# A change to a kernel

A Trainium2 kernel in Tile. Each change is traced through the code before it is run; then its result is given, and at the end why.

## The inputs

From the reference program:

~~~python
D_MODEL = 2048
BATCH = 1
SEQ = 256
DEPTH = 2
GRID_W = 64
CTX_LEN = 256
EXPAND = 2
D_INNER = EXPAND * D_MODEL
A_WIDTH = D_INNER // 2
H_A = 8
DV_A = A_WIDTH // H_A
DK_A = DV_A // 2
QK_WIDTH = H_A * DK_A
B_WIDTH = D_INNER - A_WIDTH
G_B = 8
GB_DIM = B_WIDTH // G_B
EVEN_IN = 2 * QK_WIDTH + 2 * A_WIDTH + 2 * B_WIDTH
C_WIDTH = D_INNER
ODD_IN = 4 * C_WIDTH
CONV_W = 3
CHUNK = 128
ROPE_BASE = 10000.0
EPS = 1e-6
N_EVEN = (DEPTH + 1) // 2
N_ODD = DEPTH // 2
kernel_name = "hybrid_retnet_fnet_shortconv_prefix_dit"
_drawn_inputs = setup_inputs
def setup_inputs(seed: int = 0) -> dict:
    key = jax.random.key(seed)
    ks = jax.random.split(key, 15)
    def nrm(k, shape, scale):
        return jax.random.normal(k, shape, jnp.float32) * scale
    base = jnp.asarray(np.log(-np.log1p(-2.0 ** (-5.0 - np.arange(H_A)))), jnp.float32)
    return {
        'x': nrm(ks[0], (BATCH, SEQ, D_MODEL), 1.0),
        'c': nrm(ks[1], (BATCH, D_MODEL), 1.0),
        'ctx': nrm(ks[2], (BATCH, CTX_LEN, D_MODEL), 1.0),
        'c_ctx': nrm(ks[3], (D_MODEL,), 1.0),
        'ada_w': nrm(ks[4], (DEPTH, D_MODEL, 3 * D_MODEL), 0.5 * D_MODEL ** -0.5),
        'ada_b': nrm(ks[5], (DEPTH, 3 * D_MODEL), 0.02),
        'norm_w': 1.0 + nrm(ks[6], (DEPTH, D_MODEL), 0.02),
        'ev_w_in': nrm(ks[7], (N_EVEN, D_MODEL, EVEN_IN), D_MODEL ** -0.5),
        'ret_decay_logit': base[None, None, :] + nrm(ks[8], (N_EVEN, 2, H_A), 0.1),
        'fno_w': nrm(ks[9], (N_EVEN, G_B, GB_DIM, GB_DIM), GB_DIM ** -0.5),
        'ev_w_out': nrm(ks[10], (N_EVEN, D_INNER, D_MODEL), D_INNER ** -0.5),
        'od_w_in': nrm(ks[11], (N_ODD, D_MODEL, ODD_IN), D_MODEL ** -0.5),
        'conv_w': nrm(ks[12], (N_ODD, CONV_W, C_WIDTH), CONV_W ** -0.5),
        'od_w_out': nrm(ks[13], (N_ODD, C_WIDTH, D_MODEL), C_WIDTH ** -0.5),
        'final_norm_w': 1.0 + nrm(ks[14], (D_MODEL,), 0.02),
    }
def setup_inputs(seed=0):
    import zlib
    import numpy as np
    out = dict(_drawn_inputs(seed))
    spreads = {}
    factors = {'norm_w': 4.967, 'final_norm_w': 2.785}
    for name, (base, spread) in spreads.items():
        noise = np.random.default_rng([zlib.crc32(name.encode()), seed]).standard_normal(out[name].shape)
        drawn = base * np.exp(spread * noise) if base else spread * noise
        out[name] = __import__('jax').numpy.asarray(drawn.astype(out[name].dtype))
    for name, factor in factors.items():
        out[name] = (out[name] * factor).astype(out[name].dtype)
    return out
~~~

## The kernel

This version passes the check below.

~~~python
from contextlib import ExitStack
import numpy as np
import concourse.bass as bass
from concourse import mybir
F32 = mybir.dt.float32
F32R = mybir.dt.float32r
AF = mybir.ActivationFunctionType
ALU = mybir.AluOpType
AX = mybir.AxisListType
D = 2048
T = 256
H = 8
DK = 128
P = 128
EPS = 1e-6
C_C, C_CC, C_AB0, C_NW0, C_ABG, C_NW1, C_FNW, C_LOG, C_CV = 0, 16, 32, 64, 80, 144, 160, 176, 192
N_COLS = 288
K_D, K_CK, K_SK, K_CQ, K_SQ, K_SEL = 0, 512, 768, 1024, 1280, 1536
N_CST = 1538
def body(tc, a, out):
    nc = tc.nc
    es = ExitStack()
    with es:
        const = es.enter_context(tc.tile_pool(name="const", bufs=1))
        acts = es.enter_context(tc.tile_pool(name="acts", bufs=1))
        wp = es.enter_context(tc.tile_pool(name="wp", bufs=3))
        pp = es.enter_context(tc.tile_pool(name="pp", bufs=3, space=bass.MemoryType.PSUM))
        ap = es.enter_context(tc.tile_pool(name="ap", bufs=2, space=bass.MemoryType.PSUM))
        def psum(name):
            return pp.tile([P, 2, 512], F32, tag="ps", name=name)
        def bank(name):
            return ap.tile([P, 512], F32, tag="bk", name=name)
        def act_tile(tag, name):
            return acts.tile([P, 2, 512], F32R, tag=tag, name=name)
        def mm(o, l, r, start, stop):
            nc.tensor.matmul(o, l, r, start=start, stop=stop, skip_group_check=True)
        def sub(o, x, hi):
            nc.vector.tensor_tensor(o, x, hi.bitcast(F32), op=ALU.subtract)
        def mul(o, x, y):
            nc.vector.tensor_tensor(o, x, y, op=ALU.mult)
        def add(o, x, y):
            nc.vector.tensor_tensor(o, x, y, op=ALU.add)
        cols = const.tile([P, N_COLS], F32, name="cols")
        nc.sync.dma_start(cols[:], a["cols"])
        ones = const.tile([P, P], F32, name="ones")
        nc.vector.memset(ones[:], 1.0)
        eps = const.tile([P, 1], F32, name="eps")
        nc.vector.memset(eps[:], EPS)
        gv = const.tile([P, 64], F32, name="gv")
        mods = const.tile([P, 64], F32, name="mods")
        lg = const.tile([P, 48], F32, name="lg")
        sc32 = const.tile([P, 16, 32], F32, name="sc32")
        def load_raw(src):
            raw = wp.tile([P, 2048], F32, tag="raw", name="raw")
            nc.sync.dma_start(raw[:], src)
            return raw
        def split_w(raw, spare=None):
            parts = []
            for pc in range(4):
                sl = raw[:, pc * 512:(pc + 1) * 512]
                if spare and pc == 3:
                    hi, lo = spare()
                else:
                    hi = wp.tile([P, 512], F32R, tag="whi", bufs=6, name="whi")
                    lo = wp.tile([P, 512], F32R, tag="wlo", bufs=6, name="wlo")
                nc.scalar.copy(hi[:], sl)
                sub(lo[:], sl, hi[:])
                parts.append((hi, lo))
            return parts
        tasks, stages = [], []
        turn = [0]
        def bg():
            turn[0] ^= 1
            if tasks and turn[0]:
                tasks.pop(0)()
        def hook():
            if stages:
                f = stages.pop(0)
                if f is not None:
                    f()
        def group_t(wd, i0, nkt, streams):
            ps = [psum("gT") for _ in streams]
            for kt in range(nkt):
                raw = load_raw(wd[i0 + kt])
                bg()
                for pc, (hi, lo) in enumerate(split_w(raw)):
                    for k2 in range(2):
                        kc = kt * 8 + pc * 2 + k2
                        fst, lst = kc == 0, kc == nkt * 8 - 1
                        for t, st in zip(ps, streams):
                            x = st[kc // 2]
                            for m in range(2):
                                c0 = k2 * 256 + m * 128
                                mm(t[:, m, :], hi[:, c0:c0 + 128], x[:, kc % 2, :], fst, False)
                                mm(t[:, m, 0:256], lo[:, c0:c0 + 128], x[:, kc % 2, 0:256], False, lst)
                    if pc % 2:
                        hook()
            return ps
        def group_n(wd, i0, streams):
            ps = [psum("gN") for _ in streams]
            for kt in range(4):
                raw = load_raw(wd[i0 + kt])
                bg()
                for pc, (hi, lo) in enumerate(split_w(raw)):
                    kc = kt * 4 + pc
                    fst, lst = kc == 0, kc == 15
                    for t, st in zip(ps, streams):
                        x = st[kc // 2]
                        for m in range(2):
                            xh = x[:, kc % 2, m * 128:m * 128 + 128]
                            xl = x[:, kc % 2, 256 + m * 128:256 + m * 128 + 128]
                            mm(t[:, m, :], xh, hi[:], fst, False)
                            mm(t[:, m, :], xl, hi[:], False, False)
                            mm(t[:, m, :], xh, lo[:], False, lst)
                    if pc % 2:
                        hook()
            return ps
        def lr(pool, t, name="t2", bufs=5):
            r = pool.tile([P, 2, 256], F32, tag="t2", bufs=5, name="lr_r")
            nc.scalar.copy(r[:], t[:, :, 256:512])
            s = pool.tile([P, 2, 256], F32, tag=name, bufs=bufs, name=name)
            add(s[:], t[:, :, 0:256], r[:])
            return s
        def rstd_bc(pool, ps_sum, n):
            r = pool.tile([P, 256], F32, tag="rstd", bufs=2, name="rstd")
            nc.scalar.activation(r[:], ps_sum, AF.Sqrt, bias=eps[:], scale=1.0 / n)
            nc.vector.reciprocal(r[:], r[:])
            return r
        def modulate(pool, dst, x, col, shift, rs):
            t = pool.tile([P, 256], F32, tag="modt", bufs=3, name="modt")
            nc.vector.scalar_tensor_tensor(t[:], x, col, rs[:], op0=ALU.mult, op1=ALU.mult)
            nc.scalar.activation(dst[:, 0:256], t[:], AF.Identity, bias=shift)
            nc.vector.scalar_tensor_tensor(dst[:, 256:512], t[:], shift, dst[:, 0:256].bitcast(F32),
                                           op0=ALU.add, op1=ALU.subtract)
        def split_act(dst, y):
            nc.scalar.copy(dst[:, :, 0:256], y)
            sub(dst[:, :, 256:512], y, dst[:, :, 0:256])
        hx = [act_tile(f"hx{e}", f"hx{e}") for e in range(8)]
        hc = [act_tile(f"c{e}", f"hc{e}") for e in range(8)]
        r_es = ExitStack()
        rp = r_es.enter_context(tc.tile_pool(name="ret", bufs=1))
        cst = rp.tile([P, N_CST], F32, name="cst")
        nc.sync.dma_start(cst[:], a["cst"])
        xT = [acts.tile([P, 4, 256], F32, tag=f"a{q}", name=f"xT{q}") for q in range(4)]
        cT = [acts.tile([P, 4, 256], F32, tag=f"a{4 + q}", name=f"cT{q}") for q in range(4)]
        def load_x(tiles, src):
            for q in range(4):
                nc.sync.dma_start(tiles[q][:], src[:, q * 4:q * 4 + 4, :])
        def load_ada(e):
            got = []
            for kq in range(4):
                src = a["ada0"][e * 4 + kq]
                if kq == 1:
                    raw = rp.tile([P, 2048], F32, tag="v", bufs=1, name="raw")
                    nc.sync.dma_start(raw[:], src)
                else:
                    raw = load_raw(src)
                got.append(raw)
            return got
        def norm_sums(tiles, rs, ps):
            acc = rp.tile([P, 4, 256], F32, tag="m4", bufs=2, name="nacc")
            for q in range(4):
                if q == 0:
                    nc.scalar.square(acc[:], tiles[q][:])
                    continue
                sq = rp.tile([P, 4, 256], F32, tag="m4", bufs=2, name="sq4")
                nc.scalar.square(sq[:], tiles[q][:])
                add(acc[:], acc[:], sq[:])
            add(acc[:, 0:2, :], acc[:, 0:2, :], acc[:, 2:4, :])
            for k in range(2):
                mm(ps[:, 0:256], ones[:], acc[:, k, :], k == 0, k == 1)
            nc.scalar.activation(rs[:], ps[:, 0:256], AF.Sqrt, bias=eps[:], scale=1.0 / D)
            nc.vector.reciprocal(rs[:], rs[:])
        scol = const.tile([P, 32], F32, name="scol")
        nc.scalar.activation(scol[:], cols[:, C_C:C_C + 32], AF.Silu)
        nc.vector.tensor_copy(sc32[:, :, 0:16], scol[:, 0:16].unsqueeze(2).to_broadcast([P, 16, 16]))
        nc.vector.tensor_copy(sc32[:, :, 16:32], scol[:, 16:32].unsqueeze(2).to_broadcast([P, 16, 16]))
        nc.vector.tensor_scalar(cols[:, C_AB0:C_AB0 + 16], cols[:, C_AB0:C_AB0 + 16], 1.0, None, op0=ALU.add)
        rs_x = rp.tile([P, 256], F32, tag="rstd", bufs=2, name="rs_x")
        rs_c = rp.tile([P, 256], F32, tag="rstd", bufs=2, name="rs_c")
        load_x(xT, a["xT"])
        pk, pvx, pvc = psum("pk"), psum("pvx"), psum("pvc")
        norm_sums(xT, rs_x, pvx[:, 0, :])
        gp, pq = bank("gemv"), bank("pq")
        def gemv(raw, kq):
            for t in range(4):
                mm(gp[32 * t:32 * t + 32, :], sc32[:, kq * 4 + t, :], raw[:, t * 512:t * 512 + 512], kq == 0, kq == 3)
        def gather():
            gs = rp.tile([P, 512], F32, tag="t2", bufs=5, name="gs")
            nc.vector.tensor_copy(gs[:], gp[:])
            return gs
        def modulation(e, gs):
            for n in range(4):
                mm(gp[:, 2 * n:2 * n + 2], gs[:, n * 128:n * 128 + 128], cst[:, K_SEL:K_SEL + 2], True, True)
            md = rp.tile([P, 4, 2], F32, tag="md", bufs=2, name="md")
            add(md[:, 0:2, :], gp[:, 0:4].rearrange("p (n s) -> p n s", s=2),
                cols[:, C_AB0 + 2 * e:C_AB0 + 2 * e + 2].unsqueeze(2).to_broadcast([P, 2, 2]))
            add(md[:, 2:4, :], gp[:, 4:8].rearrange("p (n s) -> p n s", s=2),
                cols[:, C_AB0 + 16 + 2 * e:C_AB0 + 18 + 2 * e].unsqueeze(2).to_broadcast([P, 2, 2]))
            mul(md[:, 0:2, :], md[:, 0:2, :],
                cols[:, C_NW0 + 2 * e:C_NW0 + 2 * e + 2].unsqueeze(2).to_broadcast([P, 2, 2]))
            return md
        def mod_stream(e, md, s):
            dst, src, rs = ((hx, xT, rs_x), (hc, cT, rs_c))[s]
            for k2 in range(2):
                kc = 2 * e + k2
                modulate(rp, dst[e][:, k2, :], src[kc // 4][:, kc % 4, :], md[:, k2, s:s + 1],
                         md[:, 2 + k2, s:s + 1], rs)
        def main_k(e, k2, w):
            hi, lo = w
            kc = 2 * e + k2
            for x, blocks in ((hx[e], kq_x), (hc[e], k_c)):
                xh, xl = x[:, k2, 0:256], x[:, k2, 256:512]
                for c0, t, m in blocks:
                    o = t[:, m * 256:m * 256 + 256]
                    mm(o, hi[:, c0:c0 + 128], xh, kc == 0 and m == 0, False)
                    mm(o, hi[:, c0:c0 + 128], xl, False, False)
                    mm(o, lo[:, c0:c0 + 128], xh, False, kc == 15)
        def main_v(e, k2, w):
            hi, lo = w
            kc = 2 * e + k2
            for x, t in ((hx[e], pvx), (hc[e], pvc)):
                for m in range(2):
                    xh, xl = x[:, k2, m * 128:m * 128 + 128], x[:, k2, 256 + m * 128:256 + m * 128 + 128]
                    mm(t[:, m, :], xh, hi[:], kc == 0, False)
                    mm(t[:, m, :], xl, hi[:], False, False)
                    mm(t[:, m, :], xh, lo[:], False, kc == 15)
        kq_x = [(0, pk[:, 0, :], 0), (128, pk[:, 0, :], 1), (256, pq, 0), (384, pq, 1)]
        k_c = [(0, pk[:, 1, :], 0), (128, pk[:, 1, :], 1)]
        def prepare(e, raws):
            for kq in range(4):
                gemv(raws[kq], kq)
            return modulation(e, gather())
        def spare():
            return (rp.tile([P, 512], F32R, tag="sga", bufs=2, name="whi"),
                    rp.tile([P, 512], F32R, tag="ot", bufs=2, name="wlo"))
        mds = [prepare(0, load_ada(0))]
        mod_stream(0, mds[0], 0)
        wraw = load_raw(a["w0s"][0])
        load_x(cT, a["ctxT"])
        norm_sums(cT, rs_c, pvc[:, 0, :])
        mod_stream(0, mds[0], 1)
        mds.append(prepare(1, load_ada(1)))
        mod_stream(1, mds[1], 0)
        mod_stream(1, mds[1], 1)
        for e in range(8):
            w = split_w(wraw, spare)
            more = e < 6
            if e < 7:
                wraw = load_raw(a["w0s"][e + 1])
            raws = load_ada(e + 2) if more else None
            main_k(e, 0, w[0])
            if more:
                gemv(raws[0], 0)
            main_v(e, 0, w[1])
            if more:
                gemv(raws[1], 1)
                gemv(raws[2], 2)
            main_k(e, 1, w[2])
            if more:
                gemv(raws[3], 3)
                gs = gather()
            main_v(e, 1, w[3])
            if more:
                md = modulation(e + 2, gs)
                mod_stream(e + 2, md, 0)
                mod_stream(e + 2, md, 1)
        scb = const.tile([P, 2048], F32, name="scb")
        nc.sync.dma_start(scb[:], a["cb"])
        nc.scalar.activation(scb[:], scb[:], AF.Silu)
        def mk_task(j):
            def f():
                raw = load_raw(a["adaT"][j])
                nc.vector.tensor_tensor_reduce(out=raw[:], in0=raw[:], in1=scb[:], scale=1.0, scalar=0.0,
                                               op0=ALU.mult, op1=ALU.add, accum_out=gv[:, j:j + 1])
            return f
        tasks.extend(mk_task(j) for j in range(64))
        nc.scalar.activation(lg[:, 0:16], cols[:, C_LOG:C_LOG + 16], AF.Exp)
        nc.vector.tensor_scalar(lg[:, 16:32], lg[:, 0:16], 256.0 * -1.0, None, op0=ALU.mult)
        nc.vector.tensor_scalar(lg[:, 32:48], lg[:, 0:16], -1.0, None, op0=ALU.mult)
        tabD = cst[:, K_D:K_D + 512]
        def masks(h):
            m = rp.tile([P, 4, 256], F32, tag="m4", bufs=2, name="mask")
            t1 = rp.tile([P, 512], F32, tag="t2", bufs=5, name="mt")
            t2 = rp.tile([P, 512], F32, tag="t2", bufs=5, name="mt")
            mx = m[:, 0:2, :].rearrange("p a b -> p (a b)")
            mc = m[:, 2:4, :].rearrange("p a b -> p (a b)")
            nc.vector.tensor_scalar(t1[:], tabD, 0.0, lg[:, 32 + h:33 + h], op0=ALU.max, op1=ALU.mult)
            nc.vector.tensor_scalar(t2[:], tabD, 0.0, lg[:, 8 + h:9 + h], op0=ALU.min, op1=ALU.mult)
            add(t1[:], t1[:], t2[:])
            nc.scalar.activation(mx, t1[:], AF.Exp)
            nc.scalar.activation(t2[:], tabD, AF.Exp, scale=lg[:, 32 + h:33 + h], bias=lg[:, 16 + h:17 + h])
            nc.scalar.activation(mc, tabD, AF.Exp, scale=lg[:, 8 + h:9 + h], bias=lg[:, 24 + h:25 + h])
            add(mc, mc, t2[:])
            return m
        def rope(t, tag, cc, ss):
            sw = rp.tile([P, 2, 256], F32, tag="t2", bufs=5, name="sw")
            nc.scalar.copy(sw[0:64, :, :], t[64:128, :, :])
            nc.scalar.copy(sw[64:128, :, :], t[0:64, :, :])
            o = rp.tile([P, 2, 256], F32, tag=tag, bufs=1, name=tag)
            mul(o[:], t, cst[:, cc:cc + 256].unsqueeze(1).to_broadcast([P, 2, 256]))
            mul(sw[:], sw[:], cst[:, ss:ss + 256].unsqueeze(1).to_broadcast([P, 2, 256]))
            add(o[:], o[:], sw[:])
            return o
        def retention(hh, m, q, k, kc, v):
            got = {}
            def scores():
                for j2, src in enumerate((k, kc)):
                    S = bank("S")
                    for jc in range(2):
                        mm(S[:, jc * 256:jc * 256 + 256], src[:, hh, jc * 128:jc * 128 + 128], q[:, hh, :], True, True)
                    mx = m[:, 2 * j2:2 * j2 + 2, :].rearrange("p a b -> p (a b)")
                    mul(mx, S[:], mx)
            def values():
                o = got["o"] = bank("o")
                vv = v()
                for e in range(2):
                    for jc in range(4):
                        mm(o[:, e * 256:e * 256 + 256], vv[:, jc, hh * 256 + e * 128:hh * 256 + e * 128 + 128],
                           m[:, jc, :], jc == 0, jc == 3)
                sq = got["sq"] = rp.tile([P, 2, 256], F32, tag="t2", bufs=5, name="sq")
                nc.scalar.square(sq[:], o[:].rearrange("p (e t) -> p e t", e=2))
                add(sq[:, 0, :], sq[:, 0, :], sq[:, 1, :])
            def norm():
                ps = bank("ss")
                mm(ps[:, 0:256], ones[:], got["sq"][:, 0, :], True, True)
                rs = rstd_bc(rp, ps[:, 0:256], 256)
                t = got["t"] = rp.tile([P, 2, 256], F32, tag="ot", bufs=2, name="ot")
                mul(t[:], got["o"][:].rearrange("p (e t) -> p e t", e=2), rs[:].unsqueeze(1).to_broadcast([P, 2, 256]))
            return scores, values, norm, got
        def silu_lr(pool, t, tag, nb=2):
            s = lr(pool, t)
            g = pool.tile([P, 2, 256], F32, tag=tag, bufs=nb, name=tag)
            nc.scalar.activation(g[:], s[:], AF.Silu)
            return g
        w0 = a["w0"]
        iw = 0
        yA = [None] * 8
        for pr in range(4):
            mk = [masks(2 * pr), masks(2 * pr + 1)]
            vbox = []
            if pr == 0:
                kc = rp.tile([P, 2, 256], F32, tag="kc", bufs=1, name="kc")
                nc.scalar.copy(kc[:], pk[:, 1, :].rearrange("p (m t) -> p m t", m=2))
                k = rope(pk[:, 0, :].rearrange("p (m t) -> p m t", m=2), "k", K_CK, K_SK)
                q = rope(pq[:].rearrange("p (m t) -> p m t", m=2), "q", K_CQ, K_SQ)
            else:
                tk, tkc = group_t(w0, iw, 2, [hx, hc])
                iw += 2
                k = rope(lr(rp, tk)[:], "k", K_CK, K_SK)
                kc = lr(rp, tkc, "kc", 1)
                tq, = group_t(w0, iw, 2, [hx])
                iw += 2
                q = rope(lr(rp, tq)[:], "q", K_CQ, K_SQ)
            h0, h1 = [retention(hh, mk[hh], q, k, kc, lambda: vbox[0]) for hh in range(2)]
            if pr == 0:
                pv = [pvx, pvc]
                stages += [None, h0[0], h1[0], h0[1], h0[2], h1[1], None, h1[2]]
            else:
                stages += [None, h0[0], None, h1[0], None, None, None, None]
                stages += [None, h0[1], None, h0[2], None, h1[1], None, h1[2]]
                pv = group_n(w0, iw, [hx, hc])
                iw += 4
            v = rp.tile([P, 4, 512], F32, tag="v", bufs=1, name="v")
            vbox.append(v)
            nc.scalar.copy(v[:, 0:2, :], pv[0][:])
            nc.scalar.copy(v[:, 2:4, :], pv[1][:])
            sga = []
            for hh in range(2):
                tg, = group_t(w0, iw, 2, [hx])
                iw += 2
                sga.append(silu_lr(rp, tg, "sga"))
            for hh, hd in enumerate((h0, h1)):
                y = yA[2 * pr + hh] = act_tile(f"a{2 * pr + hh}", f"yA{2 * pr + hh}")
                t = hd[3]["t"]
                mul(t[:], t[:], sga[hh][:])
                split_act(y, t[:])
        r_es.close()
        f_es = ExitStack()
        fp = f_es.enter_context(tc.tile_pool(name="fou", bufs=1))
        tr = fp.tile([P, 2, 512], F32, tag="ul", name="tr")
        nc.sync.dma_start(tr[:], a["dft"])
        th = fp.tile([P, 2, 512], F32R, name="th")
        tl = fp.tile([P, 2, 512], F32R, name="tl")
        nc.scalar.copy(th[:], tr[:])
        sub(tl[:], tr[:], th[:])
        ys = yA + [None] * 8
        def fourier(g):
            got = {}
            def tables():
                wgh = fp.tile([P, 2, 256], F32R, tag="wgh", name="wgh")
                wgl = fp.tile([P, 2, 256], F32R, tag="wgl", name="wgl")
                wr = got["wr"]
                nc.scalar.copy(wgh[:], wr[:])
                sub(wgl[:], wr[:], wgh[:])
                zh = fp.tile([P, 2, 512], F32R, tag="zh", name="zh")
                zl = fp.tile([P, 2, 512], F32R, tag="zl", name="zl")
                for c in range(2):
                    pz = bank("pz")
                    for cs in range(2):
                        o = pz[:, cs * 256:cs * 256 + 256]
                        for c2 in range(2):
                            c0 = cs * 256 + c * 128
                            mm(o, th[:, c2, c0:c0 + 128], wgh[:, c2, :], c2 == 0, False)
                            mm(o, tl[:, c2, c0:c0 + 128], wgh[:, c2, :], False, False)
                            mm(o, th[:, c2, c0:c0 + 128], wgl[:, c2, :], False, c2 == 1)
                    nc.scalar.copy(zh[:, c, 0:256], pz[:, 0:256])
                    sub(zl[:, c, 0:256], pz[:, 0:256], zh[:, c, 0:256])
                    nc.scalar.activation(zh[:, c, 256:512], pz[:, 256:512], AF.Copy, scale=-1.0)
                    nc.vector.scalar_tensor_tensor(zl[:, c, 256:512], pz[:, 256:512], -1.0,
                                                   zh[:, c, 256:512].bitcast(F32), op0=ALU.mult, op1=ALU.subtract)
                got["z"] = zh, zl
            def tokens():
                uh, ul = ubox[-1]
                ph = fp.tile([P, 2, 512], F32R, tag="ph", name="ph")
                pl = fp.tile([P, 2, 512], F32R, tag="pl", name="pl")
                for ch in range(2):
                    pP = bank("pP")
                    c0 = (g % 2) * 256 + ch * 128
                    for lc in range(2):
                        mm(pP[:], uh[:, lc, c0:c0 + 128], th[:, lc, :], lc == 0, False)
                        mm(pP[:], ul[:, lc, c0:c0 + 128], th[:, lc, :], False, False)
                        mm(pP[:], uh[:, lc, c0:c0 + 128], tl[:, lc, :], False, lc == 1)
                    nc.scalar.copy(ph[:, ch, :], pP[:])
                    sub(pl[:, ch, :], pP[:], ph[:, ch, :])
                got["p"] = ph, pl
            def product():
                (zh, zl), (ph, pl) = got["z"], got["p"]
                py = got["y"] = bank("py")
                for d in range(2):
                    o = py[:, d * 256:d * 256 + 256]
                    n = 0
                    for c in range(2):
                        for cs in range(2):
                            c0 = cs * 256 + d * 128
                            zh_, zl_ = zh[:, c, c0:c0 + 128], zl[:, c, c0:c0 + 128]
                            ph_, pl_ = ph[:, c, cs * 256:cs * 256 + 256], pl[:, c, cs * 256:cs * 256 + 256]
                            mm(o, zh_, ph_, n == 0, False)
                            mm(o, zh_, pl_, False, False)
                            mm(o, zl_, ph_, False, n == 3)
                            n += 1
            def gate(sgb):
                y = fp.tile([P, 2, 256], F32, tag="t2", bufs=5, name="yf")
                mul(y[:], got["y"][:].rearrange("p (d t) -> p d t", d=2), sgb[:])
                ys[8 + g] = act_tile(f"c{g}", f"yB{g}")
                split_act(ys[8 + g], y[:])
            def load():
                wr = got["wr"] = fp.tile([P, 2, 256], F32, tag="wr", bufs=1, name="wr")
                nc.sync.dma_start(wr[:], a["fno"][g])
            return load, tables, tokens, product, gate
        ubox = []
        last = None
        for gp in range(4):
            g0, g1 = fourier(2 * gp), fourier(2 * gp + 1)
            g0[0]()
            stages += [None, last, None, None, g0[1], None, None, None]
            stages += [None, g0[2], None, g0[3], None, g1[1], g1[2], None]
            pu, = group_n(w0, iw, [hx])
            iw += 4
            uh = fp.tile([P, 2, 512], F32R, tag="uh", name="uh")
            ul = fp.tile([P, 2, 512], F32R, tag="ul", name="ul")
            nc.scalar.copy(uh[:], pu[:])
            sub(ul[:], pu[:], uh[:])
            ubox.append((uh, ul))
            g1[0]()
            tg, = group_t(w0, iw, 2, [hx])
            iw += 2
            g0[4](silu_lr(fp, tg, "sgb", 1))
            tg, = group_t(w0, iw, 2, [hx])
            iw += 2
            sgb = silu_lr(fp, tg, "sgb", 1)
            def last(g1=g1, sgb=sgb):
                g1[3]()
                g1[4](sgb)
        stages += [None, last]
        t_out, = group_t(a["w0o"], 0, 4, [ys])
        f_es.close()
        def finish_mods(first, last):
            while len(tasks) > 64 - last:
                tasks.pop(0)()
            add(mods[:, first:last], gv[:, first:last], cols[:, C_ABG + first:C_ABG + last])
        finish_mods(0, 16)
        l1 = es.enter_context(tc.tile_pool(name="l1", bufs=1))
        x1 = [l1.tile([P, 2, 256], F32, name=f"x1_{b}") for b in range(8)]
        def residual(t, b, gcol, xin, dst, acc):
            s = lr(l1, t)
            sq = l1.tile([P, 2, 256], F32, tag="t2", bufs=5, name="sq")
            for m in range(2):
                nc.vector.scalar_tensor_tensor(dst[:, m, :], s[:, m, :], mods[:, gcol + 2 * b + m:gcol + 2 * b + m + 1],
                                               xin[:, m, :], op0=ALU.mult, op1=ALU.add)
            if b == 0:
                nc.scalar.square(acc[:], dst[:])
            else:
                nc.scalar.square(sq[:], dst[:])
                add(acc[:], acc[:], sq[:])
        def total(acc):
            ps = psum("tot")
            mm(ps[:, 0, 0:256], ones[:], acc[:, 0, :], True, False)
            mm(ps[:, 0, 0:256], ones[:], acc[:, 1, :], False, True)
            return rstd_bc(l1, ps[:, 0, 0:256], D)
        acc0 = l1.tile([P, 2, 256], F32, tag="acc", name="acc0")
        for b in range(8):
            xr = l1.tile([P, 2, 256], F32, tag="t2", bufs=5, name="xr")
            nc.sync.dma_start(xr[:], a["xT"][:, 2 * b:2 * b + 2, :])
            if b:
                t_out, = group_t(a["w0o"], 4 * b, 4, [ys])
            residual(t_out, b, 0, xr, x1[b], acc0)
        finish_mods(16, 48)
        nc.vector.scalar_tensor_tensor(mods[:, 16:32], mods[:, 16:32], 1.0, cols[:, C_NW1:C_NW1 + 16],
                                       op0=ALU.add, op1=ALU.mult)
        rs1 = total(acc0)
        h1 = [act_tile(f"hx{e}", f"h1_{e}") for e in range(8)]
        for kc in range(16):
            modulate(l1, h1[kc // 2][:, kc % 2, :], x1[kc // 2][:, kc % 2, :], mods[:, 16 + kc:17 + kc],
                     mods[:, 32 + kc:33 + kc], rs1)
        w1 = a["w1"]
        y1 = []
        for b in range(16):
            tcg, = group_t(w1, b * 8, 2, [h1])
            scg = lr(l1, tcg, "scg", 2)
            txt, = group_t(w1, b * 8 + 2, 2, [h1])
            z = lr(l1, txt, "z", 2)
            mul(z[:], z[:], scg[:])
            cv = l1.tile([P, 2, 256], F32, tag="cv", bufs=2, name="cv")
            for m in range(2):
                w = [cols[:, C_CV + j * 32 + 2 * b + m:C_CV + j * 32 + 2 * b + m + 1] for j in range(3)]
                z4 = z[:, m, :].rearrange("p (r w) -> p r w", w=64)
                c4 = cv[:, m, :].rearrange("p (r w) -> p r w", w=64)
                nc.vector.tensor_scalar(cv[:, m, :], z[:, m, :], w[1], None, op0=ALU.mult)
                nc.vector.scalar_tensor_tensor(c4[:, :, 1:64], z4[:, :, 0:63], w[0], c4[:, :, 1:64],
                                               op0=ALU.mult, op1=ALU.add)
                nc.vector.scalar_tensor_tensor(c4[:, :, 0:63], z4[:, :, 1:64], w[2], c4[:, :, 0:63],
                                               op0=ALU.mult, op1=ALU.add)
            tbg, = group_t(w1, b * 8 + 4, 2, [h1])
            sbg = lr(l1, tbg)
            mul(cv[:], cv[:], sbg[:])
            tg, = group_t(w1, b * 8 + 6, 2, [h1])
            sg = silu_lr(l1, tg, "t2", 5)
            mul(cv[:], cv[:], sg[:])
            y1.append(act_tile(f"a{b}" if b < 8 else f"c{b - 8}", f"y1_{b}"))
            split_act(y1[b], cv[:])
        finish_mods(48, 64)
        acc1 = l1.tile([P, 2, 256], F32, tag="acc", name="acc1")
        for b in range(8):
            t, = group_t(a["w1o"], 4 * b, 4, [y1])
            residual(t, b, 48, x1[b], x1[b], acc1)
        rs2 = total(acc1)
        for b in range(8):
            o = l1.tile([P, 2, 256], F32, tag="t2", bufs=5, name="fo")
            for m in range(2):
                nc.vector.scalar_tensor_tensor(o[:, m, :], x1[b][:, m, :], cols[:, C_FNW + 2 * b + m:C_FNW + 2 * b + m + 1],
                                               rs2[:], op0=ALU.mult, op1=ALU.mult)
            nc.sync.dma_start(out[:, 2 * b:2 * b + 2, :], o[:])
def _tile_t(w):
    k = w.shape[0] // 1024
    return w.reshape(k, 8, P, 256).transpose(0, 2, 1, 3).reshape(k, P, 2048)
def _tile_n(w):
    return w.reshape(4, 4, P, 512).transpose(0, 2, 1, 3).reshape(4, P, 2048)
def _col(v):
    return v.reshape(-1, P).T
def _layout(i):
    f = {n: np.asarray(v) for n, v in i.items()}
    ada, w0, w1 = f["ada_w"], f["ev_w_in"][0], f["od_w_in"][0]
    ab = f["ada_b"]
    a = {}
    a["xT"] = f["x"][0].T.reshape(16, P, T).transpose(1, 0, 2)
    a["ctxT"] = f["ctx"][0].T.reshape(16, P, T).transpose(1, 0, 2)
    conv = np.concatenate([_col(f["conv_w"][0, j]) for j in range(3)], axis=1)
    a["cols"] = np.concatenate([
        _col(f["c"][0]), _col(f["c_ctx"]), _col(ab[0, D:2 * D]), _col(ab[0, 0:D]), _col(f["norm_w"][0]),
        _col(ab[0, 2 * D:]), _col(ab[1, D:2 * D]), _col(ab[1, 0:D]), _col(ab[1, 2 * D:]),
        _col(f["norm_w"][1]), _col(f["final_norm_w"]),
        np.broadcast_to(f["ret_decay_logit"][0].reshape(1, 16), (P, 16)), conv], axis=1)
    a["cb"] = np.broadcast_to(f["c"][0][None, :], (P, D))
    s = np.stack([ada[0][:, D:2 * D], ada[0][:, 0:D]])
    s = s.reshape(2, 4, 4, P, 8, 256).transpose(4, 1, 3, 2, 0, 5)
    a["ada0"] = s.reshape(32, P, 2048)
    g = np.concatenate([ada[0][:, 2 * D:].T, ada[1][:, D:2 * D].T, ada[1][:, 0:D].T, ada[1][:, 2 * D:].T])
    a["adaT"] = g.reshape(64, P, D)
    qo, ko, vo, gao, uo, gbo = 0, 1024, 2048, 4096, 6144, 8192
    st = np.concatenate([w0[:, ko:ko + 256], w0[:, qo:qo + 256], w0[:, vo:vo + 512]], axis=1)
    a["w0s"] = st.reshape(8, 2, P, 1024).transpose(0, 2, 1, 3).reshape(8, P, 2048)
    ts = []
    for pr in range(4):
        if pr:
            ts.append(_tile_t(w0[:, ko + 256 * pr:ko + 256 * pr + 256]))
            ts.append(_tile_t(w0[:, qo + 256 * pr:qo + 256 * pr + 256]))
            ts.append(_tile_n(w0[:, vo + 512 * pr:vo + 512 * pr + 512]))
        for hh in range(2):
            o = gao + 512 * pr + 256 * hh
            ts.append(_tile_t(w0[:, o:o + 256]))
    for gp in range(4):
        ts.append(_tile_n(w0[:, uo + 512 * gp:uo + 512 * gp + 512]))
        for gg in range(2):
            o = gbo + 512 * gp + 256 * gg
            ts.append(_tile_t(w0[:, o:o + 256]))
    a["w0"] = np.concatenate(ts)
    a["w0o"] = np.concatenate([_tile_t(f["ev_w_out"][0][:, 256 * b:256 * b + 256]) for b in range(8)])
    ts = []
    for b in range(16):
        for part in (1, 2, 0, 3):
            ts.append(_tile_t(w1[:, part * 4096 + 256 * b:part * 4096 + 256 * b + 256]))
    a["w1"] = np.concatenate(ts)
    a["w1o"] = np.concatenate([_tile_t(f["od_w_out"][0][:, 256 * b:256 * b + 256]) for b in range(8)])
    a["fno"] = f["fno_w"][0].reshape(8, 2, P, 256).transpose(0, 2, 1, 3)
    j = np.arange(256).reshape(2, P)
    dd = (np.arange(256)[None, None, :] - j[:, :, None]).astype(np.float32)
    pos = np.arange(T)
    inv = np.float32(10000.0) ** (-np.arange(32, dtype=np.float32) / np.float32(32))
    ang = np.concatenate([(pos // 64).astype(np.float32)[:, None] * inv[None],
                          (pos % 64).astype(np.float32)[:, None] * inv[None]], axis=1).astype(np.float32)
    cs, sn = np.cos(ang).T.astype(np.float32), np.sin(ang).T.astype(np.float32)
    ck = np.concatenate([cs, cs])
    sk = np.concatenate([-sn, sn])
    ks = np.float32(DK ** -0.5)
    sel = np.zeros((P, 2), np.float32)
    sel[0::32, 0] = 1.0
    sel[16::32, 1] = 1.0
    a["cst"] = np.concatenate([dd.transpose(1, 0, 2).reshape(P, 512), ck, sk, ck * ks, sk * ks, sel], axis=1)
    l = np.arange(256)
    th = 2 * np.pi * ((l[:, None] * l[None, :]) % 256) / 256
    dft = np.concatenate([np.cos(th) / 16, np.sin(th) / 16], axis=1).astype(np.float32)
    a["dft"] = dft.reshape(2, P, 512).transpose(1, 0, 2)
    return {n: np.ascontiguousarray(v, dtype=np.float32) for n, v in a.items()}
def kernel(**inputs):
    import concourse.bacc as bacc
    import concourse.tile as tile
    from concourse.bass_utils import run_bass_kernel_spmd
    arrays = _layout(inputs)
    nc = bacc.Bacc("TRN2", target_bir_lowering=False, num_devices=1)
    aps = {n: nc.dram_tensor(n, v.shape, F32, kind="ExternalInput").ap() for n, v in arrays.items()}
    out = nc.dram_tensor("out", (P, 16, T), F32, kind="ExternalOutput").ap()
    with tile.TileContext(nc) as tc:
        body(tc, aps, out)
    r = run_bass_kernel_spmd(nc, [arrays], core_ids=[0])
    o = r.results[0]["out"]
    return np.ascontiguousarray(o.transpose(1, 0, 2).reshape(D, T).T)[None]
~~~

## The check

Each version is built for the chip and then run in the instruction-level simulator with its race detector on. The run must end, and the outputs must be finite and agree with the reference within bounds. A version can fail by a data race, a semaphore race, a deadlock, NaN or inf, wrong values, a read of memory that it has not written, or a refusal by the build. The simulator fills memory that was never written with NaN and refuses most reads of bytes that still belong to an earlier tile. Tile gives a tile its slot at its first write; tiles of one tag take their slots in the order in which the code first writes them, while other ready work may be reordered; a deadlock over slots is found when the kernel is built.

## Change 1, to the kernel above

~~~diff
--- before.py
+++ after.py
@@ -243,8 +243,9 @@
         mds.append(prepare(1, load_ada(1)))
         mod_stream(1, mds[1], 0)
         mod_stream(1, mds[1], 1)
+        wn = split_w(wraw, spare)
         for e in range(8):
-            w = split_w(wraw, spare)
+            w = wn
             more = e < 6
             if e < 7:
                 wraw = load_raw(a["w0s"][e + 1])
@@ -253,6 +254,8 @@
             if more:
                 gemv(raws[0], 0)
             main_v(e, 0, w[1])
+            if e < 7:
+                wn = split_w(wraw, spare)
             if more:
                 gemv(raws[1], 1)
                 gemv(raws[2], 2)
@@ -378,67 +381,91 @@
         r_es.close()
         f_es = ExitStack()
         fp = f_es.enter_context(tc.tile_pool(name="fou", bufs=1))
-        tr = fp.tile([P, 2, 512], F32, tag="ul", name="tr")
-        nc.sync.dma_start(tr[:], a["dft"])
-        th = fp.tile([P, 2, 512], F32R, name="th")
-        tl = fp.tile([P, 2, 512], F32R, name="tl")
-        nc.scalar.copy(th[:], tr[:])
-        sub(tl[:], tr[:], th[:])
+        def table(src, n, name):
+            tr = fp.tile([P, 2, n], F32, tag="uf", name="tr")
+            nc.sync.dma_start(tr[:], src)
+            hi = fp.tile([P, 2, n], F32R, name=name + "h")
+            lo = fp.tile([P, 2, n], F32R, name=name + "l")
+            nc.scalar.copy(hi[:], tr[:])
+            sub(lo[:], tr[:], hi[:])
+            return hi, lo
+        th, tl = table(a["dft"], 512, "t")
+        ch, cl = table(a["dftc"], 256, "c")
+        odd_h = fp.tile([P, 4, 128], F32R, name="odd_h")
+        odd_l = fp.tile([P, 4, 128], F32R, name="odd_l")
+        mid_h = fp.tile([P, 4, 32], F32R, name="mid_h")
+        mid_l = fp.tile([P, 4, 32], F32R, name="mid_l")
+        zero = fp.tile([P, 4, 32], F32, tag="t2", bufs=5, name="zero")
+        nc.vector.memset(zero[:], 0.0)
+        for t in (mid_h, mid_l):
+            nc.vector.tensor_copy(t[:], zero[:])
+        for t in (odd_h, odd_l):
+            nc.vector.tensor_copy(t[:, :, 0:1], zero[:, :, 0:1])
+        def fold(pu):
+            u = fp.tile([P, 4, 256], F32, tag="uf", name="uf")
+            nc.scalar.copy(u[:].rearrange("p a c -> p (a c)"), pu[:].rearrange("p a c -> p (a c)"))
+            ev = fp.tile([P, 4, 128], F32, tag="t2", bufs=5, name="ev")
+            od = fp.tile([P, 4, 128], F32, tag="t2", bufs=5, name="od")
+            nc.scalar.copy(ev[:, :, 0:1], u[:, :, 0:1])
+            add(ev[:, :, 1:128], u[:, :, 1:128], u[:, :, 255:128:-1])
+            nc.vector.tensor_tensor(od[:, :, 1:128], u[:, :, 1:128], u[:, :, 255:128:-1], op=ALU.subtract)
+            eh = fp.tile([P, 4, 128], F32R, tag="eh", name="eh")
+            el = fp.tile([P, 4, 128], F32R, tag="el", name="el")
+            nc.scalar.copy(eh[:], ev[:])
+            sub(el[:], ev[:], eh[:])
+            nc.scalar.copy(odd_h[:, :, 1:128], od[:, :, 1:128])
+            sub(odd_l[:, :, 1:128], od[:, :, 1:128], odd_h[:, :, 1:128])
+            nc.scalar.copy(mid_h[:, :, 0:1], u[:, :, 128:129])
+            sub(mid_l[:, :, 0:1], u[:, :, 128:129], mid_h[:, :, 0:1])
+            return (eh, el), (odd_h, odd_l), (mid_h, mid_l)
         ys = yA + [None] * 8
         def fourier(g):
             got = {}
+            def mm3(o, x, y, start, stop):
+                mm(o, x[0], y[0], start, False)
+                mm(o, x[1], y[0], False, False)
+                mm(o, x[0], y[1], False, stop)
+            def split_bank(ps, name):
+                hi = fp.tile([P, 2, 256], F32R, tag=name + "h", name=name + "h")
+                lo = fp.tile([P, 2, 256], F32R, tag=name + "l", name=name + "l")
+                p2 = ps[:].rearrange("p (a c) -> p a c", a=2)
+                nc.scalar.copy(hi[:], p2)
+                sub(lo[:], p2, hi[:])
+                return hi, lo
             def tables():
                 wgh = fp.tile([P, 2, 256], F32R, tag="wgh", name="wgh")
                 wgl = fp.tile([P, 2, 256], F32R, tag="wgl", name="wgl")
                 wr = got["wr"]
                 nc.scalar.copy(wgh[:], wr[:])
                 sub(wgl[:], wr[:], wgh[:])
-                zh = fp.tile([P, 2, 512], F32R, tag="zh", name="zh")
-                zl = fp.tile([P, 2, 512], F32R, tag="zl", name="zl")
-                for c in range(2):
-                    pz = bank("pz")
-                    for cs in range(2):
-                        o = pz[:, cs * 256:cs * 256 + 256]
-                        for c2 in range(2):
-                            c0 = cs * 256 + c * 128
-                            mm(o, th[:, c2, c0:c0 + 128], wgh[:, c2, :], c2 == 0, False)
-                            mm(o, tl[:, c2, c0:c0 + 128], wgh[:, c2, :], False, False)
-                            mm(o, th[:, c2, c0:c0 + 128], wgl[:, c2, :], False, c2 == 1)
-                    nc.scalar.copy(zh[:, c, 0:256], pz[:, 0:256])
-                    sub(zl[:, c, 0:256], pz[:, 0:256], zh[:, c, 0:256])
-                    nc.scalar.activation(zh[:, c, 256:512], pz[:, 256:512], AF.Copy, scale=-1.0)
-                    nc.vector.scalar_tensor_tensor(zl[:, c, 256:512], pz[:, 256:512], -1.0,
-                                                   zh[:, c, 256:512].bitcast(F32), op0=ALU.mult, op1=ALU.subtract)
-                got["z"] = zh, zl
+                pz = bank("pz")
+                for r in range(2):
+                    for c2 in range(2):
+                        mm3(pz[:, r * 256:r * 256 + 256],
+                            (ch[:, c2, r * 128:r * 128 + 128], cl[:, c2, r * 128:r * 128 + 128]),
+                            (wgh[:, c2, :], wgl[:, c2, :]), c2 == 0, c2 == 1)
+                got["z"] = split_bank(pz, "z")
             def tokens():
-                uh, ul = ubox[-1]
-                ph = fp.tile([P, 2, 512], F32R, tag="ph", name="ph")
-                pl = fp.tile([P, 2, 512], F32R, tag="pl", name="pl")
-                for ch in range(2):
-                    pP = bank("pP")
-                    c0 = (g % 2) * 256 + ch * 128
-                    for lc in range(2):
-                        mm(pP[:], uh[:, lc, c0:c0 + 128], th[:, lc, :], lc == 0, False)
-                        mm(pP[:], ul[:, lc, c0:c0 + 128], th[:, lc, :], False, False)
-                        mm(pP[:], uh[:, lc, c0:c0 + 128], tl[:, lc, :], False, lc == 1)
-                    nc.scalar.copy(ph[:, ch, :], pP[:])
-                    sub(pl[:, ch, :], pP[:], ph[:, ch, :])
-                got["p"] = ph, pl
+                even, odd, mid = ubox[-1]
+                pP = bank("pP")
+                for lc in range(2):
+                    i = 2 * lc + g % 2
+                    mm3(pP[:, 0:256], [t[:, i, :] for t in even],
+                        (th[:, lc, 0:256], tl[:, lc, 0:256]), lc == 0, lc == 1)
+                for lc in range(2):
+                    i = 2 * lc + g % 2
+                    mm3(pP[:, 256:512], [t[:, i, :] for t in odd],
+                        (th[:, lc, 256:512], tl[:, lc, 256:512]), lc == 0, False)
+                    mm3(pP[0:32, 256:512], [t[:, i, :] for t in mid],
+                        (th[:, lc, 0:256], tl[:, lc, 0:256]), False, lc == 1)
+                got["p"] = split_bank(pP, "p")
             def product():
                 (zh, zl), (ph, pl) = got["z"], got["p"]
                 py = got["y"] = bank("py")
                 for d in range(2):
-                    o = py[:, d * 256:d * 256 + 256]
-                    n = 0
-                    for c in range(2):
-                        for cs in range(2):
-                            c0 = cs * 256 + d * 128
-                            zh_, zl_ = zh[:, c, c0:c0 + 128], zl[:, c, c0:c0 + 128]
-                            ph_, pl_ = ph[:, c, cs * 256:cs * 256 + 256], pl[:, c, cs * 256:cs * 256 + 256]
-                            mm(o, zh_, ph_, n == 0, False)
-                            mm(o, zh_, pl_, False, False)
-                            mm(o, zl_, ph_, False, n == 3)
-                            n += 1
+                    for r in range(2):
+                        mm3(py[:, d * 256:d * 256 + 256], [t[:, r, d * 128:d * 128 + 128] for t in (zh, zl)],
+                            (ph[:, r, :], pl[:, r, :]), r == 0, r == 1)
             def gate(sgb):
                 y = fp.tile([P, 2, 256], F32, tag="t2", bufs=5, name="yf")
                 mul(y[:], got["y"][:].rearrange("p (d t) -> p d t", d=2), sgb[:])
@@ -457,11 +484,7 @@
             stages += [None, g0[2], None, g0[3], None, g1[1], g1[2], None]
             pu, = group_n(w0, iw, [hx])
             iw += 4
-            uh = fp.tile([P, 2, 512], F32R, tag="uh", name="uh")
-            ul = fp.tile([P, 2, 512], F32R, tag="ul", name="ul")
-            nc.scalar.copy(uh[:], pu[:])
-            sub(ul[:], pu[:], uh[:])
-            ubox.append((uh, ul))
+            ubox.append(fold(pu))
             g1[0]()
             tg, = group_t(w0, iw, 2, [hx])
             iw += 2
@@ -621,6 +644,8 @@
     th = 2 * np.pi * ((l[:, None] * l[None, :]) % 256) / 256
     dft = np.concatenate([np.cos(th) / 16, np.sin(th) / 16], axis=1).astype(np.float32)
     a["dft"] = dft.reshape(2, P, 512).transpose(1, 0, 2)
+    chan = np.concatenate([dft[:, 0:129], -dft[:, 257:384]], axis=1)
+    a["dftc"] = chan.reshape(2, P, 256).transpose(1, 0, 2)
     return {n: np.ascontiguousarray(v, dtype=np.float32) for n, v in a.items()}
 def kernel(**inputs):
     import concourse.bacc as bacc
@@ -630,7 +655,7 @@
     nc = bacc.Bacc("TRN2", target_bir_lowering=False, num_devices=1)
     aps = {n: nc.dram_tensor(n, v.shape, F32, kind="ExternalInput").ap() for n, v in arrays.items()}
     out = nc.dram_tensor("out", (P, 16, T), F32, kind="ExternalOutput").ap()
-    with tile.TileContext(nc) as tc:
+    with tile.TileContext(nc, schedule_with_timeline_sim=True) as tc:
         body(tc, aps, out)
     r = run_bass_kernel_spmd(nc, [arrays], core_ids=[0])
     o = r.results[0]["out"]
~~~

### Trace

1. The hunks in order.
- Stage loop: `split_w(wraw, spare)` runs once before the loop and then after `main_v(e, 0, w[1])` for e < 7. Tags `whi`, `wlo`, `sga`, `ot`, `raw`.
- `fou` pool: new helper `table`, new tiles `ch`, `cl`, `odd_h/l`, `mid_h/l`, `zero`, and `fold` with tags `uf`, `t2`, `eh`, `el`.
- `tables`: one bank `pz`, with `[P, 2, 256]` splits.
- `tokens`: one bank `pP`, including a 32-partition matmul group.
- `product`: two r steps in place of four (c, cs) steps.
- Caller: `ubox.append(fold(pu))`.
- Host: new array `dftc`. Context: `schedule_with_timeline_sim=True`.

2. Stage loop, slots. Can the earlier split exhaust `whi` (6) or the spares (2 each)? Before the loop, w(0) takes 3 `whi`, 3 `wlo`, one `sga` and one `ot`. At e=0 the new split takes 3 more of each plus the second spare pair: 6 and 2, exactly full. At e=1 the next split needs 3 again; w(0) had its last readers in `main_v(0, 1, w[3])`, traced earlier. At e=6 w(7) is made; at e=7 nothing is made and `w = wn` uses it. No first write waits for a reader that is traced later.

3. Stage loop, `raw` (3 slots). At e=0 the order is wraw(1), ada kq 0, kq 2, kq 3, with kq 1 in tag `v`. The fourth load can get a slot when `gemv(raws[0], 0)` finishes, which depends on `raws[0]`, `sc32` and the earlier accesses to `gp`, not on the fourth load. The wraw(1) reader now comes earlier than before, so it frees sooner. `wraw` is rebound at the top of the iteration and split within it, so w(e+1) gets `w0s[e+1]`. No cycle.

4. Tags in `table`. The tiles `hi` and `lo` carry no tag. Would th and ch share one slot, both staying live? `x1` is built untagged in a comprehension with names `x1_0` to `x1_7`, bufs=1, and all eight stay live, so the given name makes the tag. `th`, `tl`, `ch`, `cl` are separate, and none coincides with `eh`, `zh` or `ph`.

5. Space in bytes per partition.
- const: 1152 + 512 + 32 + 256 + 256 + 192 + 2048 + 128 + 8192 = 12768.
- acts: 24 × 4096 = 98304. wp: 3 × 8192 + 12 × 2048 = 49152.
- fou: `uf` 4096, th/tl 8192, ch/cl 4096, odd 4096, mid 1024, `t2` 10240, eh/el 4096, wgh/wgl 4096, z 4096, p 4096, `wr` 2048, `sgb` 2048 = 52224.
- Sum 212448. The Trainium skill's SBUF page gives about 208 KiB usable after scratch, which is 212992 bytes. This leaves 544 bytes. The former fou was 51200, so growth is 1024. It fits by that count, though narrowly; small builder constants are not printed.

6. Initial contents. `zero` is memset, then copied over all of mid_h and mid_l and over column 0 of odd_h and odd_l. `fold` writes odd columns 1:128 and mid column 0. `od` column 0 is never written; both readers take `od[:, :, 1:128]`. `ev` has column 0 from ScalarE and 1:128 from VectorE before it is read whole. `u` is fully written. No unwritten byte is read.

7. Operands of `fold`. `pu` is [128, 2, 512]; flattened against u [128, 4, 256], index i = 2·token chunk + group, matching `i = 2 * lc + g % 2`. The slice `255:128:-1` gives 255 down to 129, 127 elements, equal to 1:128. A step of -1 is legal for VectorE (the skill's VectorE page names step ±1 and the SBUF page does not forbid it); whether the slicing helper takes it is not shown. All are SBUF operands at partition 0. The PSUM read is ScalarE only, so no two engines read the banks of `pu`.

8. Persistent tiles across trips. Fold(gp=1) rewrites odd_h while tokens of g1 in gp=0 must have read it. Hooks: `group_n` has 4 × 2 = 8, each `group_t` 2 × 2 = 4. Stages 1 to 8 fall in group_n; g0[2] and g0[3] in the first group_t; g1[1] and g1[2] in the second. All readers are traced before the next group_n and fold, so the dependency tracker orders the rewrite. `ubox[-1]` is appended before the first group_t. For gp=3, `last` runs in the output group.

9. z, p and banks. z(g0) is read by g0[3] before g1[1] replaces it; z(g1) is read by `last` at hook 2, before g0[1] at hook 5. py(g0) is held until gate, traced before group_t two; then pz and pP use the two banks. In `split_bank` the VectorE subtraction reads hi, hence follows the ScalarE read of the same bank.

10. Accumulation bits in pP. Even part: columns 0:256, start at lc=0, finished before the odd part. Odd lc=0 starts and clears the bank's bits; the even data stays, as the skill's PSUM page says only bits are cleared. The odd matmul then sets bits for columns 256:512 on all quadrants. Mid writes partitions 0:32, one quadrant, without start, and adds. Odd lc=1 and mid lc=1 add. The PSUM page says `last_mm` has no effect, so the missing stop on partitions 32 to 127 changes nothing, and `skip_group_check=True` is set. All these matmuls use K=128, so no two row tiles meet.

11. Mathematics. Cosine rows satisfy Z(256-k)=Z(k), sine rows are odd. `chan` has cosines 0 to 128 (129 columns) and negative sines 1 to 127 (dft columns 257:384, 127 columns): 256. Block r=1 has cosine 128 at partition 0 and -sine p at p≥1. pP second half: partition 0 gets mid by cosine plus zero odd; p≥1 gets odd by sine plus zero mid. The sum over r equals the former sum with zS negated. `dft` is still [256, 512] where `chan` is formed. Both factors keep 1/16. Values agree.

12. Names. `ch` was a loop variable in `tokens`; that loop is gone, and `tables` reads the outer pair. The body-level `t` is not captured by any later closure unassigned.

13. Scheduler flag. It changes the choice of order; the dependencies and slot order remain. Its implementation is not printed.

14. Weighing. Nothing traced leads to a failure. The riskiest new access is the 32-partition accumulation into pP, closed by the odd start matmul that precedes it in the same bank. Residual risk lies in the 544-byte margin, the reversed slice and the scheduler option, all of them build refusals. The forecast is a pass.

Verdict before the run: it passes the check (chance of passing: 82 in 100).

### Result

The version passed the check.

## Why change 1 passed

A near version was refused by the build:

~~~text
ValueError: Not enough space for pool "fou" with 51.5 kb per partition, max_allocated=0 in MemoryType.SB. There was 51.375 kb per partition left
  Pool allocated at kernel.py:383
  line 659, in kernel: body(tc, aps, out)
  line 23, in body: with es:
~~~

From that version to this one:

~~~diff
--- before.py
+++ after.py
@@ -396,5 +396,5 @@
         mid_h = fp.tile([P, 4, 32], F32R, name="mid_h")
         mid_l = fp.tile([P, 4, 32], F32R, name="mid_l")
-        zero = fp.tile([P, 4, 32], F32, name="zero")
+        zero = fp.tile([P, 4, 32], F32, tag="t2", bufs=5, name="zero")
         nc.vector.memset(zero[:], 0.0)
         for t in (mid_h, mid_l):
~~~

The closest place is the SBUF space of pool `fou`. The near version gave `zero` a slot of its own: `[P, 4, 32]` in F32 is 512 bytes per partition. Its message names 51.5 kb wanted (52736 bytes) and 51.375 kb left (52608 bytes), 128 bytes too many.

The line `zero = fp.tile([P, 4, 32], F32, tag="t2", bufs=5, name="zero")` puts the tile in the five 2048-byte slots that `ev`, `od`, `lr` and `yf` already pay for. The pool falls to 52224 bytes, 384 under what was left.

Sharing is safe: `zero` is read only by the copies into `mid_h`, `mid_l`, `odd_h` and `odd_l`, all written before `fold` first takes a `t2` slot. `fold` afterwards writes only columns 1:128 of the odd tiles and column 0 of the mid tiles, so the zeros persist.

The deciding rule comes from the message: a pool must fit in the bytes left per partition. The code's tag supplies the saving. The simulator pass also covers the 32-partition accumulation into `pP`; the chip was not run.

The trace in hindsight. Step 5 decided it: 52224 bytes for `fou` is exact, and equals the near version's 52736 less 512. Its margin is false: "This leaves 544 bytes". The message gives 52608 left, so the margin is 384; the printed code does not account for the 160-byte difference. Step 14 repeats the false figure as "the 544-byte margin". Step 6 covers the contents of `zero`, but no step says why its shared `t2` slot may be reused; that check closes on the order of the code. Step 4 infers the tag rule from `x1`, and step 13 rests on a scheduler whose code is not printed. The pass settles, for this build and simulator, the space margin, the reversed slice `255:128:-1` and the scheduler option.

To carry over. When a change adds persistent tiles to a nearly full pool, add every tag's bytes times its bufs and compare with what is left, allowing for a few hundred bytes not printed. For a short-lived tile moved to a shared tag, check that its last read is written before its slot, one of the tag's `bufs`, is needed again.
